# A change to a kernel

A Trainium2 kernel in Tile. Each change is traced through the code before it is run; then its result is given, and at the end why.

## The inputs

From the reference program:

~~~python
D_MODEL = 1024
BATCH = 1
SEQ = 256
DEPTH = 2
N_A_LAYERS = DEPTH // 2
N_B_LAYERS = DEPTH - N_A_LAYERS
D_FF = 2816
A_HEADS = 8
A_KEY_DIM = 128
A_VAL_DIM = D_MODEL // A_HEADS
A_FORGET_DIM = A_HEADS * A_KEY_DIM
A_VAL_WIDTH = A_HEADS * A_VAL_DIM
A_IN_WIDTH = 2 * A_FORGET_DIM + 2 * A_VAL_WIDTH
A_CHUNK = 64
B_WINDOWS = (128, 512, 2048)
B_DILATIONS = (1, 4, 16)
B_GROUPS = 3
B_HEADS = 16
B_HEAD_DIM = D_MODEL // B_HEADS
B_QKV_WIDTH = B_GROUPS * B_HEADS * B_HEAD_DIM
B_BLOCK = 128
NUM_BUCKETS = 32
MAX_DISTANCE = 2048
EPS = 1e-6
N_A_LAYERS_2 = DEPTH // 2
N_B_LAYERS_2 = DEPTH - N_A_LAYERS_2
HEAD_DIM = 64
SB_HEADS = D_MODEL // HEAD_DIM
SWA_Q_HEADS = D_MODEL // HEAD_DIM
SWA_KV_HEADS = 4
SWA_GROUP = SWA_Q_HEADS // SWA_KV_HEADS
WINDOW = 128
Q_BLOCK = 128
ROPE_THETA = 10000.0
RMS_EPS = 1e-6
FFN_RES_SCALE = 0.5
_drawn_inputs = setup_inputs
def setup_inputs(seed=0):
    out = dict(first_inputs(seed))
    for name, value in second_inputs(seed + 1).items():
        if name != "x":
            out[name + "_2"] = value
    return out
def setup_inputs(seed=0):
    import zlib
    import numpy as np
    out = dict(_drawn_inputs(seed))
    spreads = {}
    factors = {'k_gain': 3.381,
     'b_q_gain': 3.607,
     'ffn1_norm_2': 6.31,
     'mix_norm_2': 4.928,
     'ffn2_norm_2': 7.312,
     'kv_norm_2': 8.0,
     'swa_sinks_2': 166.074,
     'final_norm_2': 23.987}
    for name, (base, spread) in spreads.items():
        noise = np.random.default_rng([zlib.crc32(name.encode()), seed]).standard_normal(out[name].shape)
        drawn = base * np.exp(spread * noise) if base else spread * noise
        out[name] = __import__('jax').numpy.asarray(drawn.astype(out[name].dtype))
    for name, factor in factors.items():
        out[name] = (out[name] * factor).astype(out[name].dtype)
    return out
~~~

## The kernel

This version passes the check below. Parts that the changes do not touch are left out, as marked.

~~~python
import heapq
from contextlib import ExitStack
import numpy as np
import concourse.bass as bass
import concourse.tile as tile
from concourse import mybir
from concourse._compat import with_exitstack
F32 = mybir.dt.float32
F32R = mybir.dt.float32r
I32 = mybir.dt.int32
AF = mybir.ActivationFunctionType
ALU = mybir.AluOpType
AX = mybir.AxisListType
PSUM = bass.MemoryType.PSUM
DRAM = bass.MemoryType.DRAM
P = 128
D = 1024
SEQ = 256
NT = 2
D_FF = 2816
EPS = 1e-6
NEG = -1.0e30
RAW = 5
RING = 8
STAG = 5
HOP = 0.15
HOLD = 5
PACE = (9.0, 9.0, 2.0, 1.0, 0.5, 0.5, 0.3, 0.3, 0.3)
SLK = 0.8
WINDOWS = (128, 512, 2048)
DILATIONS = (1, 4, 16)
LV = (1, 2, 4, 8, 16, 32, 64)
MASKED = 5
VW = 512
GW = 128
VD = VW + 3 * GW
MARKS = []
def _bucket(dist):
    dist = np.asarray(dist, np.int32)
    large = 16 + (np.log(np.maximum(dist, 1) / 16) / np.log(2048 / 16) * 16).astype(np.int32)
    return np.where(dist < 16, dist, np.minimum(large, 31)).astype(np.int32)
def consts():
    i = np.arange(P)
    c = {}
    c["c_ident"] = np.eye(P, dtype=np.float32)
    c["c_rev"] = np.ascontiguousarray(np.eye(P, dtype=np.float32)[:, ::-1].reshape(P, 32, 4).transpose(0, 2, 1)).reshape(P, P)
    c["c_tri"] = (i[:, None] > i[None, :]).astype(np.float32)
    keep = i[:, None] < i[None, :]
    c["c_strict"] = np.concatenate([keep.astype(np.float32), np.where(keep, 0.0, NEG).astype(np.float32)], 1)
    causal = np.where(i[None, :] <= i[:, None], 0.0, NEG)
    upper = np.where(i[None, :] > i[:, None], 0.0, NEG)
    c["c_swa"] = np.concatenate([causal, upper, causal], 1).astype(np.float32)
    lv = np.zeros((P, MASKED, 32), np.int32)
    for n, b in enumerate(LV[0:MASKED]):
        blk = i % 32 // b
        lv[:, n, :] = (blk[:, None] % 2 == 0) & (blk[None, 0:32] == blk[:, None] + 1)
    c["c_lvl"] = lv
    c["c_diag"] = (i[:, None] % 32 == i[None, 0:32]).astype(np.float32)
    dists = (np.arange(VW) - (SEQ - 1), 4 * (np.arange(GW) - 63), 4 * (np.arange(GW) - 63))
    onehot, vmask = [], []
    for dist, w, dil in zip(dists, WINDOWS, DILATIONS):
        ok = (dist >= 0) & (dist <= w) & (dist < SEQ) & (dist % dil == 0)
        bk = _bucket(np.maximum(dist, 0))
        oh = np.zeros((P, dist.size), np.float32)
        oh[bk[ok], np.nonzero(ok)[0]] = 1.0
        onehot.append(oh)
        vmask.append(np.repeat(np.where(ok, 0.0, NEG).astype(np.float32)[None], 16, 0))
    c["c_onehot"] = np.concatenate(onehot, 1)
    c["c_vmask"] = np.concatenate([vmask[0], vmask[2], vmask[1], vmask[2]], 1)
# ... lines 70 to 76 left out
class Event:
    def __init__(self):
        self.done = False
        self.waiters = []
class Sched:
    def __init__(self):
        self.now = 0.0
        self.heap = []
        self.n = 0
        self.eng = {"act": 0.0, "dve": 0.0, "pool": 0.0}
        self.extra = 0.0
        self.banks = 8
        self.bank_q = []
    def at(self, t, gen):
        self.n += 1
        heapq.heappush(self.heap, (t, self.n, gen))
    def spawn(self, gen, dt=0.0):
        self.at(self.now + dt, gen)
    def _step(self, gen):
        try:
# ... lines 97 to 99 left out
        if isinstance(w, Event):
            if w.done:
                self.at(self.now, gen)
            else:
                w.waiters.append(gen)
        elif isinstance(w, tuple):
            if not self.bank_q and self.banks >= w[0] + w[1]:
                self.banks -= w[0]
                self.at(self.now, gen)
            else:
                self.bank_q.append((w, gen))
        else:
            self.at(w, gen)
    def free(self, n=1):
        self.banks += n
        while self.bank_q and self.banks >= sum(self.bank_q[0][0]):
            w, gen = self.bank_q.pop(0)
            self.banks -= w[0]
            self.at(self.now, gen)
    def fire(self, ev, t=0.0):
        ev.done, ev.t = True, t
        for g in ev.waiters:
            self.at(self.now, g)
        ev.waiters = []
    def pe(self, cost):
        self.now += cost
        self.extra += cost
    def adv(self, dt):
        self.extra = 0.0
        start = self.now
        while self.heap and self.heap[0][0] <= start + dt + self.extra:
            t, _, g = heapq.heappop(self.heap)
            self.now = max(self.now, t)
            self._step(g)
        self.now = max(self.now, start + dt + self.extra)
    def one(self):
        assert self.heap, "nothing left to run"
        t, _, g = heapq.heappop(self.heap)
        self.now = max(self.now, t)
        self._step(g)
    def wait(self, ev):
        while not ev.done:
            self.one()
        self.until(ev.t)
    def until(self, t):
        while self.heap and self.heap[0][0] <= t:
            self.one()
        self.now = max(self.now, t)
    def take(self, n):
        while self.banks < n:
            self.one()
        self.banks -= n
    def drain(self):
        while self.heap:
            self.one()
    def op(self, eng, cost, after=0.0):
        t = max(self.eng[eng], self.now, after) + cost
        self.eng[eng] = t
        return t + HOP
    def act(self, n, extra=0.0, after=0.0):
        return self.op("act", 0.06 + n * 0.00086 + extra, after)
    def dve(self, n, fast=False, after=0.0):
        return self.op("dve", 0.12 + n * 0.00053 if fast else 0.07 + n * 0.00104, after)
    def pool(self, n, extra=0.0, after=0.0):
        return self.op("pool", 0.15 + n * 0.0022 + extra, after)
def bcast_rows(ap, n):
    return bass.AP(tensor=ap.tensor, offset=ap.offset, ap=[[0, P], [1, n]])
def mid(ap, n):
    return bass.AP(tensor=ap.tensor, offset=ap.offset, ap=[ap.ap[0], [0, n], ap.ap[1]])
def rep(ap, n):
    return bass.AP(tensor=ap.tensor, offset=ap.offset, ap=[ap.ap[0], ap.ap[1], [0, n]])
@with_exitstack
def kernel_body(ctx: ExitStack, tc: tile.TileContext, a: dict, out: bass.AP, upto=99):
    nc = tc.nc
    S = Sched()
    sb = ctx.enter_context(tc.tile_pool(name="sb", bufs=1))
    pp = ctx.enter_context(tc.tile_pool(name="pp", bufs=1, space=PSUM))
    dr = ctx.enter_context(tc.tile_pool(name="dr", bufs=1, space=DRAM))
    names = [0]
    def nm(s):
        names[0] += 1
        return f"{s}{names[0]}"
    def bank():
        return pp.tile([P, 512], F32, tag="ps", bufs=8, name=nm("ps"))
    def small(n=8, dt=F32):
        return sb.tile([P, 16], dt, tag="sm", bufs=24, name=nm("m"))
    class Phase:
        def __init__(self, n4, n2):
            self.st = ExitStack()
            self.pool = self.st.enter_context(tc.tile_pool(name=nm("ph"), bufs=1))
            self.n4, self.n2 = n4, n2
        def s4(self, dt=F32, shape=(P, 1024)):
            return self.pool.tile(list(shape), dt, tag="s4", bufs=self.n4, name=nm("s"))
        def s2(self, dt=F32, shape=(P, 512)):
            return self.pool.tile(list(shape), dt, tag="s2", bufs=self.n2, name=nm("h"))
        def own(self, shape, dt=F32, bufs=1):
            n = nm("o")
            return self.pool.tile(list(shape), dt, tag=n, bufs=bufs, name=n)
        def close(self):
            self.st.close()
    class Rows:
        def __init__(self, parts):
            self.parts = parts
        def __getitem__(self, key):
            return self.parts[key[1] // 4][:, key[1] % 4, key[2]]
    x = sb.tile([P, NT, D], F32, name="x")
    ident = sb.tile([P, P], F32, name="ident")
    mhalf = sb.tile([P, 16], F32, name="mhalf")
    xkv_d = dr.tile([NT, P, D], F32, name="xkv_d")
    vec_d = dr.tile([16, VD], F32, name="vec_d")
    table = [None]
    def act(o, i, f, **kw):
        if f in (AF.Exp, AF.Ln) and table[0] != "le":
            nc.scalar.preload_act_table_set("natural_log_exp_and_others")
            table[0] = "le"
            S.act(0, 1.25)
        elif f == AF.Silu and table[0] != "silu":
            table[0] = "silu"
            S.act(0, 1.25)
        nc.scalar.activation(o, i, f, **kw)
# ... lines 220 to 223 left out
    def emit_dma(n):
        u, j = divmod(n, 2)
        t = sb.tile([P, 1024], F32, tag="raw", bufs=RAW, name=nm("raw"))
        nk, parts = units[u]
        nk //= 2
        v = t[:].rearrange("p (k f) -> p k f", k=nk)
        for lo, hi, src in parts:
            nc.sync.dma_start(out=v[:, :, lo:hi], in_=src[:, j * nk:(j + 1) * nk, :])
        raws[n] = t
    def emit_split(s):
        r = raws.pop(s)
        hi = sb.tile([P, 1024], F32R, tag="hi", bufs=RING, name=nm("hi"))
        lo = sb.tile([P, 1024], F32R, tag="lo", bufs=RING, name=nm("lo"))
        nc.scalar.copy(hi[:], r[:])
        w = S.dve(1024, after=S.act(1024))
        nc.vector.tensor_tensor(out=lo[:], in0=r[:], in1=hi[:].bitcast(F32), op=ALU.subtract)
        split[s] = (hi, lo, w)
        pump_dma()
    def pump_dma(ahead=RAW):
        while state["dma"] < 2 * len(units) and state["dma"] < state["split"] + ahead:
            emit_dma(state["dma"])
            state["dma"] += 1
    def can_split():
        return state["split"] < 2 * len(units) and state["split"] < state["undone"] + RING
    def next_split():
        state["split"] += 1
        emit_split(state["split"] - 1)
# ... lines 251 to 264 left out
    def get(s):
        while s not in split:
            next_split()
        hi, lo, w = split[s]
        S.until(w)
        return hi, lo
    def done(s, count=1):
        for i in range(count):
            del split[s - i]
        state["undone"] = s + 1
        S.spawn(pump(), 0.4 if count == 1 else 0.8)
    def in_chunk(w, pieces):
        for k0 in (0, 4):
            parts = []
            o = 0
            for c0, n in pieces:
                parts.append((o, o + n, w[k0 * P:(k0 + 4) * P, c0:c0 + n].rearrange("(k p) f -> p k f", p=P)))
                o += n
            units.append((4, parts))
    def in_quarter(w, c0):
        units.append((8, [(0, 256, w[:, c0:c0 + 256].rearrange("(k p) f -> p k f", p=P))]))
    def out_units(w, nk):
        for k0 in range(0, nk, 2):
            units.append((2, [(0, 1024, w[k0 * P:(k0 + 2) * P, :].rearrange("(k p) f -> p k f", p=P))]))
    def cursor():
        return 2 * len(units)
    BOTH = (0, 1)
# ... lines 292 to 309 left out
    def stagger(n, head, tail):
        head = min(head, n)
        tail = min(tail, n - head)
        order = [(i, t, BOTH) for t in range(NT) for i in range(head)]
        order += [(i, t, BOTH) for i in range(head, n - tail) for t in range(NT)]
        return order + [(i, t, (h,)) for t in range(NT) for h in BOTH for i in range(n - tail, n)]
    def late(n, a, b):
        order = [(i, 0, BOTH) for i in range(a)] + [(i, 1, BOTH) for i in range(b)]
        order += [(i, 0, (h,)) for h in BOTH for i in range(a, n)]
        return order + [(i, 1, (h,)) for h in BOTH for i in range(b, n)]
    def new_xT():
        return (sb.tile([P, 8, SEQ], F32R, tag="xT", bufs=2, name=nm("xh")),
                sb.tile([P, 8, SEQ], F32R, tag="xT", bufs=2, name=nm("xl")),
                [(Event(), Event()) for _ in range(NT)])
    def tok(t):
        return slice(t * P, (t + 1) * P)
    def gemm_in(s0, chunks, xT, on_chunk, head=0, width=512, on_step=None):
# ... lines 327 to 329 left out
        def step(i, t, hs, hi, lo):
            c, q = divmod(i, nq)
            xh, xl, ready = xT(c)
            S.wait(ready[t][q * per // 4])
            if q == 0:
                S.take(1)
# ... lines 336 to 348 left out
    def gemm_ws(s0, xT, on_chunk):
        xh, xl, ready = xT
        for t in range(NT):
            for h in range(2):
                S.wait(ready[t][h])
        S.take(2)
        bk = (bank(), bank())
        for q in range(4):
# ... lines 357 to 371 left out
            S.adv(1.28)
    def gemm_out(s0, nk, lhs, ready, finish, order=None):
        banks = {}
        def step(k, t, hs, hi, lo):
            S.wait(ready(k, t))
            if t not in banks:
                S.take(2)
# ... lines 379 to 390 left out
    def split_T(src, hi_dst, lo_dst, ev=None):
        n = len(src)
        yield (1, 0)
        ps = bank()
        for i in range(n):
            nc.tensor.transpose(ps[:, i * P:(i + 1) * P], src[i], ident[:])
        S.pe(0.11 * n)
        yield S.now + HOP
        yield from split_ps(ps[:, 0:n * P].rearrange("p (k t) -> p k t", k=n), n * P, hi_dst, lo_dst, ev)
        S.free()
    def split_ps(v, n, hi_dst, lo_dst, ev=None):
        nc.scalar.copy(hi_dst, v)
        w = S.act(n)
        nc.vector.tensor_tensor(out=lo_dst, in0=v, in1=hi_dst.bitcast(F32), op=ALU.subtract)
        w = S.dve(n, after=w)
        if ev is not None:
            S.fire(ev, w)
        yield w
    def load_all(pairs, ev, dt=6.0):
        def co():
            for o, i in pairs:
                nc.sync.dma_start(out=o, in_=i)
            S.fire(ev)
            return
            yield
        S.spawn(co(), dt)
    def load_gain(ap, queue=nc.sync):
        g = sb.tile([P, D], F32, tag="gain", bufs=2, name=nm("gain"))
        queue.dma_start(out=g[:], in_=bcast_rows(ap, D))
        return g
    def rstd_of(ss, n, count):
        r = small()
        nc.gpsimd.tensor_scalar(out=r[:, 0:n], in0=ss, scalar1=1.0 / count, scalar2=EPS,
                                op0=ALU.mult, op1=ALU.add)
        nc.gpsimd.tensor_tensor(out=r[:, 0:n], in0=r[:, 0:n], in1=mhalf[:, 0:n], op=ALU.pow)
        S.pool(8)
        return r, S.pool(8, 0.2 + 0.17 * n)
    def norm_half(t, h, r, g):
        xn = sb.tile([P, 512], F32, tag="xn", bufs=3, name=nm("xn"))
        c = slice(h * 512, (h + 1) * 512)
        nc.vector.scalar_tensor_tensor(out=xn[:], in0=x[:, t, c], scalar=r[:, 0:1], in1=g[:, c],
                                       op0=ALU.mult, op1=ALU.mult)
        return xn, S.dve(512)
    def norm_T(t, r, g, xT):
        xh, xl, ready = xT
        for h in range(2):
            xn, w = norm_half(t, h, r, g)
            yield w
            k = slice(4 * h, 4 * h + 4)
            S.spawn(last_T(split_T([xn[:, i * P:(i + 1) * P] for i in range(4)],
                                   xh[:, k, tok(t)], xl[:, k, tok(t)], ready[t][h]), t, h))
    def last_T(gen, t, h):
        yield from gen
        if t == NT - 1 and h == 1:
            state["hold"] = 0
# ... lines 446 to 470 left out
        def fin(t, h, ps):
            if t == 0 and h == 0:
                state["hold"] = 1
            c = slice(h * 512, (h + 1) * 512)
            nc.vector.scalar_tensor_tensor(out=x[:, t, c], in0=ps[:], scalar=scale, in1=x[:, t, c],
                                           op0=ALU.mult, op1=ALU.add)
            yield S.dve(512)
            if fns:
                yield from sumsq(t, h, fns, ps)
            else:
                S.free()
        return fin
    def to_xT(gain_ap, queue=nc.sync):
        g = load_gain(gain_ap, queue)
        box = []
        def fn(t, r):
            if not box:
                box.append(None)
            if xT_box[0] is None:
                xT_box[0] = new_xT()
            yield from norm_T(t, r, g, xT_box[0])
        xT_box = [None]
        return (0, fn), xT_box
    def ffn_units(w_in, w_out, kv=None):
        s0 = cursor()
        for c in range(5):
            in_chunk(w_in, [(c * 512, 512)])
            in_chunk(w_in, [(D_FF + c * 512, 512)])
            if c == 0 and kv is not None:
                in_chunk(kv, [(0, 512)])
        in_chunk(w_in, [(5 * 512, 256), (D_FF + 5 * 512, 256)])
        out_units(w_out, 22)
        return s0
    def wait_box(box, t=0):
        while box[0] is None:
            S.one()
        return box[0]
# ... lines 508 to 510 left out
        ph = Phase(12, 5)
# ... lines 512 to 549 left out
        def lhs(k, t):
            gh, gl = gT[k // 4]
            return gh[:, k % 4, tok(t)], gl[:, k % 4, tok(t)]
        gemm_out(s0, 22, lhs, lambda k, t: g_ready[k // 4, t], residual(0.5, fns()))
        ph.close()
    def hgrn2_units():
        s0 = cursor()
        w = a["a_w_in"][0]
        for c0 in (1024, 0, 1536, 512, 2048, 2560, 3072, 3584):
            in_chunk(w, [(c0, 512)])
        out_units(a["a_w_out"][0], 8)
        return s0
    def hgrn2(s0, box, fns):
        ph = Phase(15, 8)
# ... lines 564 to 567 left out
        loaded = Event()
# ... lines 569 to 593 left out
        Q, K, PR = {}, {}, {}
        q_ready = [Event(), Event()]
        f_ready = [Event(), Event()]
        V = [None, None]
        v_ready = {(c, t): Event() for c in range(2) for t in range(NT)}
        GS = {}
# ... lines 600 to 602 left out
        def on_q(qd):
            def fn(bk):
                q = ph.s4()
                for i in range(2):
                    act(q[:, i * 512:(i + 1) * 512], bk[i][:], AF.Silu)
                    S.free()
                    S.act(512)
                Q[qd] = q
                yield S.act(0)
                S.fire(q_ready[qd])
            return fn
        def chain(qd, bk):
            yield lb_ready
            K[qd], PR[qd] = ph.s4(), ph.s4()
            t2 = ph.s4()
            left = [0, 1]
            for i in range(2):
                S.spawn(chain_half(qd, i, bk[i], K[qd], PR[qd], t2, left))
# ... lines 621 to 672 left out
        def on_v(c, t, ps):
            if V[t] is None:
                V[t] = ph.s4()
            nc.scalar.copy(V[t][:, c * 512:(c + 1) * 512], ps[:])
            S.free()
            yield S.act(512)
            S.fire(v_ready[c, t])
# ... lines 680 to 699 left out
        def levels(qd):
# ... lines 701 to 713 left out
            def scores(lt, rt, b):
                ps = bank()
                n = max(b, 32)
                for i in range(8):
                    for s0 in range(0, P, 32 if b < 32 else 2 * b):
                        t0 = s0 if b < 32 else s0 + b
                        nc.tensor.matmul(ps[s0:s0 + n, i * n:(i + 1) * n], lt[:, i * P + s0:i * P + s0 + n],
                                         rt[:, i * P + t0:i * P + t0 + n], start=True, stop=True)
                S.pe(8 * (0.15 if b < 32 else 0.11))
                return ps
            def blocks(ps, n):
                return ps[:, 0:8 * n].rearrange("p (i t) -> p i t", i=8)
            def spread(n, r, c, src):
                nc.scalar.copy(sd[r, :].rearrange("p (i t) -> p i t", i=8)[:, :, c], src)
                S.act(8 * n)
# ... lines 729 to 750 left out
            def halves(s, b):
                v = s[:].rearrange("p (n two b) -> p n two b", two=2, b=b)
                return v[:, :, 0, :], v[:, :, 1, :]
            def total(b):
                last = halves(p, b)[0][:, :, b - 1:b]
                return bass.AP(tensor=last.tensor, offset=last.offset, ap=[last.ap[0], last.ap[1], [0, b]])
            def prepare(b):
# ... lines 758 to 769 left out
                return ek, eq, w, S.act(512)
            for n, b in enumerate(LV + (P,)):
                if b == 1:
                    eq = ph.s2(F32, (P, 512, 1))
                    act(eq[:], halves(p, 1)[1], AF.Exp)
                    w = S.act(512)
                    yield w
                    nc.gpsimd.tensor_tensor(out=halves(qt, 1)[1], in0=halves(q, 1)[1], in1=eq[:], op=ALU.mult)
                    w = S.pool(512, after=w)
                else:
                    ek, eq, w, w2 = factors
                    yield min(w, w2)
                    nc.gpsimd.tensor_tensor(out=halves(qt, b)[1], in0=halves(q, b)[1], in1=eq[:], op=ALU.mult)
                    w = S.pool(512, after=w)
                    nc.vector.tensor_tensor(out=halves(kt, b)[0], in0=halves(k, b)[0], in1=ek[:], op=ALU.mult)
                    w = max(w, S.dve(512, after=w2))
# ... lines 786 to 789 left out
                if b < P:
                    yield w
                    yield (1, 1)
                    pend.append((n, scores(kt if b > 1 else k, qt, b)))
                    yield S.now
            yield max(w, S.dve(0), S.act(0))
            yield (1, 1)
            ps = bank()
            for h in range(4):
                nc.tensor.matmul(ps[:, h * P:(h + 1) * P], kt[:, h * SEQ:h * SEQ + P],
                                 qt[:, h * SEQ + P:(h + 1) * SEQ], start=True, stop=True)
            S.pe(4 * 0.218)
            yield S.now
            nc.scalar.copy(so[:], ps[:])
            S.free()
            w = S.act(512)
            S.fire(turn[qd + 1])
            for t in range(NT):
                yield v_ready[qd, t]
            for t in range(NT):
                yield (1, 1)
                ps = bank()
                for h in range(4):
                    e = slice((4 * qd + h) * P, (4 * qd + h + 1) * P)
                    o = ps[:, h * P:(h + 1) * P]
                    if t == 0:
                        nc.tensor.matmul(o, sd[:, h * SEQ:h * SEQ + P], V[0][:, e], start=True, stop=True)
                    else:
                        nc.tensor.matmul(o, so[:, h * P:(h + 1) * P], V[0][:, e], start=True, stop=False)
                        nc.tensor.matmul(o, sd[:, h * SEQ + P:(h + 1) * SEQ], V[1][:, e], start=False, stop=True)
                S.pe(4 * 0.218 * (1 + t))
                S.spawn(head_out(qd, t, ps), 0.05)
                yield w
        def head_out(qd, t, ps):
# ... lines 824 to 835 left out
            for h in range(4):
                e = slice(h * P, (h + 1) * P)
                nc.vector.scalar_tensor_tensor(out=o[:, e], in0=ps[:, e], scalar=r[:, h:h + 1], in1=gs[:, e],
                                               op0=ALU.mult, op1=ALU.mult)
# ... lines 840 to 842 left out
            if qd not in oT:
                oT[qd] = (ph.s4(F32R, (P, 4, SEQ)), ph.s4(F32R, (P, 4, SEQ)))
            oh, ol = oT[qd]
            yield from split_T([o[:, i * P:(i + 1) * P] for i in range(4)], oh[:, :, tok(t)], ol[:, :, tok(t)])
            S.fire(o_ready[qd, t])
        S.spawn(lower_bounds())
        xT = wait_box(box)
        gemm_in(s0, 1, lambda c: xT, on_f0, head=4)
        S.spawn(levels(0))
        S.spawn(levels(1))
        gemm_ws(s0 + 4, xT, on_q(0))
        gemm_ws(s0 + 8, xT, lambda bk: chain(1, bk))
        gemm_ws(s0 + 12, xT, on_q(1))
        gemm_in(s0 + 16, 2, lambda c: xT, on_v)
        gemm_in(s0 + 24, 2, lambda c: xT, on_g)
        def lhs(k, t):
            oh, ol = oT[k // 4]
            return oh[:, k % 4, tok(t)], ol[:, k % 4, tok(t)]
        gemm_out(s0 + 32, 8, lhs, lambda k, t: o_ready[k // 4, t], residual(1.0, fns()), late(8, 4, 4))
        ph.close()
    def sb_units():
        s0 = cursor()
        w = a["sb_w_qkv_2"][0]
        for c in ("v0", 0, 1, "v1", 2, 3):
            if c == "v0":
                in_chunk(w, [(2048, 512)])
            elif c == "v1":
                in_chunk(w, [(2560, 512)])
            else:
                in_chunk(w, [(c * 256, 256), (1024 + c * 256, 256)])
        out_units(a["sb_w_o_2"][0], 8)
        return s0
    def stick(s0, box, fns):
        ph = Phase(8, 10)
        tri = ph.own([P, P])
        strict = ph.own([P, 2, P])
        loaded = Event()
        load_all([(tri[:], a["c_tri"]), (strict[:], a["c_strict"].rearrange("p (a b) -> p a b", a=2))], loaded)
        ones = ph.own([P, P])
        nc.gpsimd.memset(ones[:], 1.0)
        V = [ph.s4(), ph.s4()]
        v_ready = {(c, t): Event() for c in range(2) for t in range(NT)}
        oT = {}
        o_ready = [Event() for _ in range(8)]
        def on_v(c):
            def fn(_, t, ps):
                nc.scalar.copy(V[t][:, c * 512:(c + 1) * 512], ps[:])
                S.free()
                yield S.act(512)
                S.fire(v_ready[c, t])
            return fn
        def on_qk(qd):
            def fn(bk):
                qT, kT = ph.s2(F32, (P, 2, SEQ)), ph.s2(F32, (P, 2, SEQ))
                act(qT[:].rearrange("p a t -> p (a t)"), bk[0][:], AF.Copy, scale=0.125)
                S.act(512)
                S.free()
                nc.vector.tensor_copy(kT[:].rearrange("p a t -> p (a t)"), bk[1][:])
                yield max(S.dve(512), S.act(0))
                S.free()
                for pr in range(2):
                    S.spawn(pair(qd, pr, qT, kT), 3.0 * pr)
            return fn
        def pair(qd, pr, qT, kT):
            yield loaded
            yield (2, 2)
            z = (bank(), bank())
            for e in range(2):
                r = slice(64 * e, 64 * e + 64)
                nc.tensor.matmul(z[e][:, 0:SEQ], kT[r, pr, 0:P], qT[r, pr, :], start=True, stop=True)
                nc.tensor.matmul(z[e][:, SEQ:384], kT[r, pr, P:SEQ], qT[r, pr, P:SEQ], start=True, stop=True)
            S.pe(1.3)
            yield S.now
            lg = ph.s4(F32, (P, 2, 384))
            for e in range(2):
                act(lg[:, e, :], z[e][:, 0:384], AF.Abs)
                S.act(384)
            act(lg[:], lg[:], AF.Exp, scale=-1.0)
            S.act(768)
            act(lg[:], lg[:], AF.Ln, bias=1.0)
            yield S.act(768)
            lb = ph.s4(F32, (P, 2, 384))
            lm = ph.s4(F32, (P, 2, 384))
            for e in range(2):
                nc.vector.scalar_tensor_tensor(out=lm[:, e, :], in0=z[e][:, 0:384], scalar=0.0, in1=lg[:, e, :],
                                               op0=ALU.max, op1=ALU.add)
                S.dve(384)
            w = S.dve(0)
            for e in range(2):
                nc.vector.scalar_tensor_tensor(out=lb[:, e, :], in0=z[e][:, 0:384], scalar=0.0, in1=lg[:, e, :],
                                               op0=ALU.min, op1=ALU.subtract)
                S.dve(384)
                S.free()
            yield w
            def diag(s):
                v = s[:].rearrange("p e (c t) -> p e c t", c=3)
                return v[:, :, 0, :], v[:, :, 2, :]
            for v in diag(lm):
                nc.gpsimd.tensor_tensor(out=v, in0=v, in1=mid(strict[:, 0, :], 2), op=ALU.mult)
                w = S.pool(256)
            for v in diag(lb):
                nc.gpsimd.tensor_tensor(out=v, in0=v, in1=mid(strict[:, 1, :], 2), op=ALU.add)
                S.pool(256)
            yield w
            yield (2, 2)
            sf = (bank(), bank())
            for e in range(2):
                nc.tensor.matmul(sf[e][:, 0:384], tri[:], lm[:, e, :], start=True, stop=False)
                nc.tensor.matmul(sf[e][:, P:SEQ], ones[:], lm[:, e, SEQ:384], start=False, stop=True)
            S.pe(1.75)
            yield max(S.now, S.pool(0))
            for e in range(2):
                nc.vector.tensor_tensor(out=lb[:, e, :], in0=lb[:, e, :], in1=sf[e][:, 0:384], op=ALU.subtract)
                S.dve(384)
                S.free()
            yield S.dve(0)
            act(lb[:], lb[:], AF.Exp)
            yield S.act(768)
            for t in range(NT):
                yield v_ready[qd // 2, t]
            yield (1, 2)
            ps = bank()
            for e in range(2):
                h = 4 * qd + 2 * pr + e
                r = slice(64 * e, 64 * e + 64)
                c = slice(64 * h, 64 * h + 64)
                nc.tensor.matmul(ps[r, 0:SEQ], V[0][:, c], lb[:, e, 0:SEQ], start=True, stop=False)
                nc.tensor.matmul(ps[r, P:SEQ], V[1][:, c], lb[:, e, SEQ:384], start=False, stop=True)
            S.pe(1.3)
            yield S.now
            oh, ol = ph.own([P, SEQ], F32R), ph.own([P, SEQ], F32R)
            yield from split_ps(ps[:, 0:SEQ], SEQ, oh[:], ol[:])
            S.free()
            oT[2 * qd + pr] = (oh, ol)
            S.fire(o_ready[2 * qd + pr])
        xT = wait_box(box)
        gemm_in(s0, 1, lambda c: xT, on_v(0), head=4)
        gemm_ws(s0 + 4, xT, on_qk(0))
        gemm_ws(s0 + 8, xT, on_qk(1))
        gemm_in(s0 + 12, 1, lambda c: xT, on_v(1))
        gemm_ws(s0 + 16, xT, on_qk(2))
        gemm_ws(s0 + 20, xT, on_qk(3))
        def lhs(k, t):
            return oT[k][0][:, tok(t)], oT[k][1][:, tok(t)]
        gemm_out(s0 + 24, 8, lhs, lambda k, t: o_ready[k], residual(1.0, fns()), late(8, 6, 4))
        ph.close()
    SWA = {}
    def load_rope():
        cs = SWA["ph"].own([P, NT, 64])
        sn = SWA["ph"].own([P, NT, 64])
        nc.gpsimd.dma_start(out=cs[:], in_=a["c_cos"].rearrange("(t p) d -> p t d", p=P))
        nc.gpsimd.dma_start(out=sn[:], in_=a["c_sin"].rearrange("(t p) d -> p t d", p=P))
        SWA["rope"] = (cs, sn)
    def rotary(t, src, n, dst, tmp):
        cs, sn = SWA["rope"]
        nc.vector.tensor_tensor(out=dst, in0=src, in1=mid(cs[:, t, :], n), op=ALU.mult)
        S.dve(64 * n)
        for o, i in ((0, 32), (32, 0)):
            nc.vector.tensor_tensor(out=tmp[:, :, o:o + 32], in0=src[:, :, i:i + 32],
                                    in1=mid(sn[:, t, o:o + 32], n), op=ALU.mult)
            S.dve(32 * n)
        nc.vector.tensor_tensor(out=dst, in0=dst, in1=tmp, op=ALU.add)
        return S.dve(64 * n)
    def swa_kv():
        SWA["ready"] = [Event(), Event()]
        g = load_gain(a["kv_norm_2"])
        operand = [None]
        opened = Event()
        box = []
        def fn(t, r):
            yield opened
            if operand[0] is None:
                ph = box[0]
                operand[0] = (Rows([ph.s4(F32R, (P, 4, SEQ)) for _ in range(2)]),
                              Rows([ph.s4(F32R, (P, 4, SEQ)) for _ in range(2)]),
                              [(Event(), Event()) for _ in range(NT)])
            xh, xl, ready = operand[0]
            for h in range(2):
                xn, w = norm_half(t, h, r, g)
                yield w
                yield from split_T([xn[:, i * P:(i + 1) * P] for i in range(4)],
                                   xh.parts[h][:, :, tok(t)], xl.parts[h][:, :, tok(t)], ready[t][h])
        def open_(ph):
            box.append(ph)
            load_rope()
            SWA["k"] = SWA["ph"].own([P, 4, SEQ])
            SWA["v"] = SWA["ph"].own([P, NT, 256])
            S.fire(opened)
        def on_chunk(t, ps):
            ph = box[0]
            kT, V = SWA["k"], SWA["v"]
            k2 = ph.s2(F32, (P, 4, 2, 64))
            tmp = ph.s2(F32, (P, 4, 64))
            nc.scalar.copy(V[:, t, :], ps[:, 256:512])
            S.act(256)
            w = rotary(t, ps[:, 0:256].rearrange("p (h d) -> p h d", h=4), 4, k2[:, :, 0, :], tmp[:])
            S.free()
            yield w
            nc.gpsimd.tensor_copy(k2[:, :, 1, :], k2[:, :, 0, :])
            yield S.pool(256)
            yield (1, 1)
            pt = bank()
            for h in range(4):
                nc.tensor.transpose(pt[:, h * P:(h + 1) * P], k2[:, h, :, :].rearrange("p a d -> p (a d)"), ident[:])
            S.pe(0.44)
            yield S.now
            nc.scalar.copy(kT[:, :, tok(t)], pt[:].rearrange("p (h s) -> p h s", h=4))
            S.free()
            yield S.act(512)
            S.fire(SWA["ready"][t])
        return (8.0, fn), (on_chunk, open_, operand)
    def swa_units():
        s0 = cursor()
        for j in range(4):
            in_quarter(a["swa_w_q_2"][0], 256 * j)
        out_units(a["swa_w_o_2"][0], 8)
        return s0
    def swa(s0, box, fns):
        ph = Phase(8, 18)
        mask = ph.own([P, 384])
        sink = ph.own([P, 16])
        loaded = Event()
        load_all([(mask[:], a["c_swa"]), (sink[:], bcast_rows(a["swa_sinks_2"][0], 16))], loaded, 4.0)
        qT = {c: ph.s2(F32, (P, 2, SEQ)) for c in range(4)}
        q_ready = {(c, t): Event() for c in range(4) for t in range(NT)}
# ... lines 1068 to 1089 left out
            def each(heads=range(2)):
                for e in heads:
                    for t, cc in ((0, slice(0, P)), (1, slice(P, 384))):
                        yield pr[2 * u + e], t, cc, slice(2 * e + t, 2 * e + t + 1)
# ... lines 1094 to 1164 left out
            def hd(s, e):
                return s[:].rearrange("p (a e) t -> p a e t", e=2)[:, :, e, :]
# ... lines 1167 to 1178 left out
            def ta(s):
                return s[:].rearrange("p a t s -> p t a s")
# ... lines 1181 to 1188 left out
        def lhs(k, t):
            return oT[k // 2][0][:, k % 2, t, :], oT[k // 2][1][:, k % 2, t, :]
# ... lines 1191 to 1194 left out
        ph = Phase(1, 1)
# ... lines 1196 to 1216 left out
    def save_kv():
        g = load_gain(a["kv_norm"])
        rev = sb.tile([P, P], F32, name="rev")
        nc.gpsimd.dma_start(out=rev[:], in_=a["c_rev"])
        def fn(t, r):
            for h in range(2):
# ... lines 1223 to 1231 left out
                o = sb.tile([P, 512], F32, tag="xn", bufs=3, name=nm("xo"))
# ... lines 1233 to 1240 left out
        def c(g, qd):
            return g * 1024 + qd * 256
        for kind, qd in DIL_ORDER:
# ... lines 1244 to 1252 left out
    DIL_ORDER = [("q01", 0), ("k01", 0), ("q2", 0), ("k2", 0), ("v0", 0), ("v1", 0), ("v2", 0), ("k01", 1), ("q01", 1),
                 ("q01", 2), ("k01", 2), ("q2", 2), ("k2", 2), ("v0", 2), ("v1h", 2), ("v2h", 2), ("k01", 3),
                 ("q01", 3), ("v1h", 3), ("v2h", 3)]
    def dilated(s0, box, fns):
        ph = Phase(6, 8)
# ... lines 1258 to 1260 left out
        def kv_slot():
            return ph.pool.tile([P, 4, SEQ], F32R, tag="kv", bufs=4, name=nm("kv"))
# ... lines 1263 to 1295 left out
        ready = {}
        def ev(*key):
            return ready.setdefault(key, Event())
        def on_qk(kind, qd):
            isq = kind[0] == "q"
            gains = qg if isq else kg
# ... lines 1302 to 1341 left out
            return fn
        def on_v(kind, qd):
            g, half = int(kind[1]), qd // 2
            n, h0 = (4, 4 * (qd % 2)) if kind[2:] == "h" else (8, 0)
# ... lines 1346 to 1367 left out
        def load_bias(h):
            b = ph.pool.tile([P, NT, 3 * P], F32, tag="bias", bufs=2, name=nm("bias"))
            v = vec_d[:]
            for e in range(2):
                r = slice(64 * e, 64 * e + 64)
                nc.sync.dma_start(out=b[r, :, 0:SEQ], in_=bass.AP(
                    tensor=v.tensor, offset=v.offset + h * VD + e, ap=[[4, 64], [2, NT], [1, SEQ]]))
                for t in range(NT):
                    nc.sync.dma_start(out=b[r, t, SEQ:3 * P], in_=bass.AP(
                        tensor=v.tensor, offset=v.offset + h * VD + VW + e * GW, ap=[[1, 64], [GW, 2], [1, 64]]))
            bias[h] = b
# ... lines 1379 to 1382 left out
        def softmax(h):
# ... lines 1384 to 1410 left out
            p = ph.pool.tile([P, NT, 3 * P], F32, tag="p", bufs=3, name=nm("p"))
            for t in range(NT):
                def r4(ap, order):
                    return ap.rearrange(order, r=4)
# ... lines 1415 to 1441 left out
        def values(qd, j):
            half = qd // 2
            pT = []
            for e in range(2):
# ... lines 1446 to 1448 left out
                s = ph.pool.tile([P, 3, SEQ], F32, tag="pT", bufs=2, name=nm("pT"))
# ... lines 1450 to 1464 left out
                S.fire(used[h])
                pT.append(s)
            if j == 0:
                for t in range(NT):
# ... lines 1469 to 1474 left out
            for t in range(NT):
                for e in range(2):
                    nc.tensor.matmul(ot[64 * e:64 * e + 64, 0:SEQ], V0[half, t][:, hh + e, :], pT[e][:, t, :],
                                     start=(t == 0), stop=False)
            for r in range(4):
                for e in range(2):
                    c = slice(64 * r, 64 * r + 64)
                    nc.tensor.matmul(ot[64 * e:64 * e + 64, c], VR[half, r][:, hh + e, :], pT[e][:, 2, c],
                                     start=False, stop=(r == 3))
            S.pe(1.6)
            yield S.now + HOP
            of = ph.pool.tile([P, SEQ], F32, tag="of", bufs=6, name=nm("of"))
            nc.scalar.copy(of[:], ot[:, 0:SEQ].rearrange("p (r i) -> p i r", r=4))
            S.free()
            yield S.act(SEQ)
            S.spawn(put_o(2 * qd + j, of))
        kv_over = [Event(), Event()]
        parts = {}
        def put_o(n, of):
            yield kv_over[n // 4]
            if n // 4 not in parts:
                parts[n // 4] = (kv_slot(), kv_slot())
            oh, ol = (s[:, n % 4, :] for s in parts[n // 4])
            nc.scalar.copy(oh, of[:])
            yield S.act(SEQ)
            nc.vector.tensor_tensor(out=ol, in0=of[:], in1=oh.bitcast(F32), op=ALU.subtract)
            yield S.dve(SEQ)
            S.fire(o_ready[n])
        def all_values():
            for qd in range(4):
                for j in range(2):
                    yield from values(qd, j)
                S.fire(quad_done[qd])
        S.spawn(load_kvT(), 4.0)
        for h in range(16):
            S.spawn(softmax(h), 0.01 * h)
        S.spawn(all_values())
        xT = wait_box(box)
        last_kv = max(i for i, (kind, qd) in enumerate(DIL_ORDER) if kind[0] != "q")
        s1 = s0
        for i, (kind, qd) in enumerate(DIL_ORDER):
            fn = (on_v if kind[0] == "v" else on_qk)(kind, qd)
            op = xT if kind[0] == "q" else kv_op
            width = 256 if kind[2:] == "h" else 512
            nq = width // 128
            def over(step, t):
                if i == last_kv and t == NT - 1 and step in (nq // 2 - 1, nq - 1):
                    S.fire(kv_over[step // (nq // 2)])
            gemm_in(s1, 1, lambda c: op, lambda c, t, ps: fn(t, ps), head=4 if i == 0 else 0, width=width,
                    on_step=over)
            s1 += nq
        def lhs(k, t):
            oh, ol = parts[k // 4]
            return oh[:, k % 4, tok(t)], ol[:, k % 4, tok(t)]
        gemm_out(s1, 8, lhs, lambda k, t: o_ready[k], residual(1.0, fns()), late(8, 6, 4))
        ph.close()
    with tc.manual_schedule():
        ng = a["norm_gain"]
        nc.gpsimd.memset(mhalf[:], -0.5)
        nc.sync.dma_start(out=x[:, 0, :], in_=a["x"][0, tok(0)])
        nc.gpsimd.dma_start(out=ident[:], in_=a["c_ident"])
        def fw(l, j):
            return a["ffn_w_in"][l, j], a["ffn_w_out"][l, j]
        def fw2(n, l, **kw):
            return a[f"ffn{n}_w_in_2"][l], a[f"ffn{n}_w_out_2"][l]
        steps = [
            ("ffn", ng[0, 0], lambda: ffn_units(*fw(0, 0))),
            ("hgrn2", ng[0, 1], hgrn2_units),
            ("ffn", ng[0, 2], lambda: ffn_units(*fw(0, 1))),
            ("ffn", ng[1, 0], lambda: ffn_units(*fw(1, 0))),
            ("dilated", ng[1, 1], dil_units),
            ("ffn", ng[1, 2], lambda: ffn_units(*fw(1, 1))),
            ("ffn", a["ffn1_norm_2"][0], lambda: ffn_units(*fw2(1, 0))),
            ("stick", a["mix_norm_2"][0], sb_units),
            ("ffn", a["ffn2_norm_2"][0], lambda: ffn_units(*fw2(2, 0))),
            ("ffn_kv", a["ffn1_norm_2"][1], lambda: ffn_units(*fw2(1, 1), kv=a["kv_w_2"])),
            ("swa", a["mix_norm_2"][1], swa_units),
            ("ffn", a["ffn2_norm_2"][1], lambda: ffn_units(*fw2(2, 1))),
        ][:upto + 1]
        starts = [f() for _, _, f in steps]
        fn, nxt = to_xT(steps[0][1], nc.scalar)
        pump_dma(2)
        nc.sync.dma_start(out=x[:, 1, :], in_=a["x"][0, tok(1)])
        pump_dma()
        S.spawn(pump(), 8.0)
        def start(t):
            for h in range(2):
                yield (1, 0)
                yield from sumsq(t, h, [fn], bank())
        S.spawn(start(0), 4.5)
        S.spawn(start(1), 9.0)
        if len(steps) > 4:
            S.spawn(bias_rows(), 30.0)
        kv2 = None
        for n, (kind, _, _) in enumerate(steps):
            box = nxt
            nb = {}
            MARKS.append((kind, names[0]))
            def fns():
                if n + 1 == len(steps):
                    if upto < 12:
                        return []
                    g = load_gain(a["final_norm_2"])
                    def fin(t, r):
                        for h in range(2):
                            xn, w = norm_half(t, h, r, g)
                            yield w
                            nc.sync.dma_start(out=out[0, tok(t), h * 512:(h + 1) * 512], in_=xn[:])
                    return [(0, fin)]
                f, nb["box"] = to_xT(steps[n + 1][1])
                fl = [f]
                if n + 1 == 3:
                    fl.append(save_kv())
                if steps[n + 1][0] == "ffn_kv":
                    f2, nb["kv"] = swa_kv()
                    fl.append(f2)
                return fl
            if kind == "ffn":
                ffn(starts[n], box, fns)
            elif kind == "ffn_kv":
                ffn(starts[n], box, fns, kv=kv2)
            else:
                {"hgrn2": hgrn2, "stick": stick, "swa": swa, "dilated": dilated}[kind](starts[n], box, fns)
            nxt, kv2 = nb.get("box"), nb.get("kv")
        S.drain()
        if upto < 12:
            nc.sync.dma_start(out=out[0].rearrange("(t p) d -> p t d", p=P), in_=x[:])
_INS = ['x', 'norm_gain', 'ffn_w_in', 'ffn_w_out', 'a_w_in', 'a_lb_logits', 'a_out_gain', 'a_w_out', 'kv_norm',
# ... lines 1603 to 1605 left out
_OUTS = [((1, SEQ, D), 'float32')]
def kernel(**inputs):
# ... lines 1608 to 1611 left out
    from concourse.bass_utils import run_bass_kernel_spmd as _run
    nc = _bacc.Bacc("TRN2", target_bir_lowering=False, num_devices=1)
    arrays, args = {}, {}
    given = {name: _np.ascontiguousarray(inputs[name]) for name in _INS}
    for name, a in list(given.items()) + list(consts().items()):
        arrays[f"in_{name}_dram"] = a
        args[name] = nc.dram_tensor(f"in_{name}_dram", a.shape, _mybir.dt.from_np(a.dtype), kind="ExternalInput").ap()
    shape, dtype = _OUTS[0]
    dt = _mybir.dt.from_np(_np.dtype(dtype))
    out = nc.dram_tensor("out_0_dram", shape, dt, kind="ExternalOutput").ap()
# ... lines 1622 to 1626 left out
~~~

## The check

Each version is built for the chip and then run in the instruction-level simulator with its race detector on. The run must end, and the outputs must be finite and agree with the reference within bounds. A version can fail by a data race, a semaphore race, a deadlock, NaN or inf, wrong values, a read of memory that it has not written, or a refusal by the build. The simulator fills memory that was never written with NaN and refuses most reads of bytes that still belong to an earlier tile. Tile gives a tile its slot at its first write; tiles of one tag take their slots in the order in which the code first writes them, while other ready work may be reordered; a deadlock over slots is found when the kernel is built.

## Change 1, to the kernel above

~~~diff
--- before.py
+++ after.py
@@ -874,12 +874,21 @@
         return s0
     def stick(s0, box, fns):
         ph = Phase(8, 10)
-        tri = ph.own([P, P])
+        raw = ph.own([P, P])
+        tri = ph.own([P, P], F32R)
         strict = ph.own([P, 2, P])
         loaded = Event()
-        load_all([(tri[:], a["c_tri"]), (strict[:], a["c_strict"].rearrange("p (a b) -> p a b", a=2))], loaded)
-        ones = ph.own([P, P])
-        nc.gpsimd.memset(ones[:], 1.0)
+        ones = ph.own([P, P], F32R)
+        def ready():
+            got = Event()
+            load_all([(raw[:], a["c_tri"]), (strict[:], a["c_strict"].rearrange("p (a b) -> p a b", a=2))], got)
+            yield got
+            nc.gpsimd.tensor_copy(tri[:], raw[:])
+            nc.gpsimd.memset(raw[:], 1.0)
+            nc.gpsimd.tensor_copy(ones[:], raw[:])
+            yield S.pool(384)
+            S.fire(loaded)
+        S.spawn(ready())
         V = [ph.s4(), ph.s4()]
         v_ready = {(c, t): Event() for c in range(2) for t in range(NT)}
         oT = {}
@@ -944,16 +953,25 @@
                 nc.gpsimd.tensor_tensor(out=v, in0=v, in1=mid(strict[:, 1, :], 2), op=ALU.add)
                 S.pool(256)
             yield w
+            mh, ml = ph.s4(F32R, (P, 2, 384)), ph.s4(F32R, (P, 2, 384))
+            nc.scalar.copy(mh[:], lm[:])
+            yield S.act(768)
+            nc.vector.tensor_tensor(out=ml[:], in0=lm[:], in1=mh[:].bitcast(F32), op=ALU.subtract)
+            w = S.dve(768)
             yield (2, 2)
             sf = (bank(), bank())
-            for e in range(2):
-                nc.tensor.matmul(sf[e][:, 0:384], tri[:], lm[:, e, :], start=True, stop=False)
-                nc.tensor.matmul(sf[e][:, P:SEQ], ones[:], lm[:, e, SEQ:384], start=False, stop=True)
-            S.pe(1.75)
+            later = sf[0][:].rearrange("p (e t) -> p e t", e=2)[:, :, P:SEQ]
+            for i, m in enumerate((mh, ml)):
+                at = dict(start=(i == 0), stop=False)
+                nc.tensor.matmul(sf[0][:], tri[:], m[:, :, 0:SEQ], **at)
+                nc.tensor.matmul(sf[1][:, 0:SEQ], tri[:], m[:, :, SEQ:384], start=(i == 0), stop=(i == 1))
+                nc.tensor.matmul(later, ones[:], m[:, :, SEQ:384], start=False, stop=(i == 1))
+            S.pe(0.9)
             yield max(S.now, S.pool(0))
-            for e in range(2):
-                nc.vector.tensor_tensor(out=lb[:, e, :], in0=lb[:, e, :], in1=sf[e][:, 0:384], op=ALU.subtract)
-                S.dve(384)
+            for o, c in ((sf[0][:], slice(0, SEQ)), (sf[1][:, 0:SEQ], slice(SEQ, 384))):
+                nc.vector.tensor_tensor(out=lb[:, :, c], in0=lb[:, :, c], in1=o.rearrange("p (e t) -> p e t", e=2),
+                                        op=ALU.subtract)
+                S.dve(2 * (c.stop - c.start))
                 S.free()
             yield S.dve(0)
             act(lb[:], lb[:], AF.Exp)
~~~

### Trace

1. Hunks in order.
   - Setup: adds `raw` [P,P] F32, makes `tri` and `ones` F32R, and adds a coroutine `ready()`. It loads `raw` and `strict`, copies `raw` to `tri`, overwrites `raw` with 1.0, copies it to `ones`, and fires `loaded`.
   - Pair: adds tiles `mh`, `ml` in tag `s4` (8 slots of 4096 bytes; each uses 2·384·4 = 3072).
   - Matmuls: four float32 ones become six F32R ones. Banks are repacked: `sf[0]` holds query columns 0..255 of both heads, `sf[1]` holds the third block of both.
   - Subtraction: goes by column range instead of by head.

2. Can a pair read `tri`, `ones` or `strict` before they are written? `pair` begins with `yield loaded`. `ready` fires `loaded` only after emitting all three Pool instructions, and it resumes from `yield got`, which `load_all` fires after emitting both DMAs. Code order is therefore DMA, copy, memset, copy, matmul, and Tile derives the dependences. The name `ready` is local to `stick`, where the other uses are `v_ready` and `o_ready`. Closed by `S.fire(loaded)`.

3. Does `memset(raw)` destroy the triangle before `tri` has it? The copy to `tri` reads `raw` first, and Tile tracks the write-after-read and then the read-after-write into `ones`. Each Pool instruction covers the same 128 partitions, so every Q7 core reads only partitions it wrote itself. 0 and 1 survive rounding exactly. Pool touches only SBUF here. Closed.

4. SBUF growth is `raw` alone, 512 bytes per partition; `tri` and `ones` keep their size and `s4` its slot size. Small, so no sum.

5. Splitting. `mh` is a ScalarE copy of `lm` to F32R. `ml = lm - mh.bitcast(F32)` on VectorE has the same form as `emit_split`. Both SBUF inputs start at partition 0. Is `lm` final? The Pool multiplies by `strict` precede in code, and Tile orders them. The middle block `[:, :, P:SEQ]` needs no mask, being wholly causal. Rounding both parts leaves an error far below a single rounding, and `tri`/`ones` are exact.

6. PSUM shapes. `sf[0][:]` is 512 fp32, exactly one 2 KiB bank; the moving operand `m[:, :, 0:SEQ]` has 2·256 = 512 elements in e, t order. `sf[1][:, 0:SEQ]` takes 2·128 = 256. `later` is offset 128, step 256, count 2, inner 128, so columns 128..255 and 384..511, matching `m[:, :, SEQ:384]` in order. A two-dimensional output beside a three-dimensional moving operand has equal counts; ScalarE in `nc.scalar.copy(of[:], ot...)` is given unequal ranks of equal size, but the builder's matmul test is not printed, so some doubt stays.

7. Accumulation flags. i=0: the first matmul starts in `sf[0]`, clearing the bank and setting all 512 columns; the second starts in `sf[1]`, another bank; `later` adds without start. i=1: all three add. Does a start erase a partial sum? Each bank gets one start, its first matmul, as the Trainium skill's PSUM page requires. `stop` is never set on the full-width matmul of `sf[0]`, but `later`, the last matmul into that bank, sets it at i=1, and that page says `last_mm` has no observable effect on hardware. Closed.

8. Algebra. The old code gave block 0 = tri·lm0, block 1 = tri·lm1 + ones·lm2, block 2 = tri·lm2 per head. The new code gives blocks 0 and 1 in `sf[0]` (`ones` part into block 1 only) and block 2 in `sf[1]`. Subtraction: `lb[:, :, 0:256]` meets `sf[0]` viewed [2,256], and `lb[:, :, 256:384]` meets `sf[1]` viewed [2,128]. Values match. Each VectorE instruction has a single PSUM input. `S.free()` runs twice, balancing `(2, 2)`.

9. Names: `for o, c` in the pair reuses `c`, later reassigned as `c = slice(64 * h, ...)`. `w = S.dve(768)` is not yielded, so the matmul may be emitted while `ml` is still being computed. Tile makes PE wait.

10. Slots of `s4`: V holds two, leaving six. Can pairs exhaust them with releases that come later in code? Live tiles of one pair at its yields: after Ln 1 (`lg`); after the min/max block 2, because `lg`'s last reader has been emitted; after `mh` 3; after `ml` again 3, since `lm` is finished; after the `sf` matmuls 1; after the value matmuls 0. Transients are 3 while `lb`/`lm` are written and 4 at `ml`.
   - First trip: pairs A and B of quad 0, 3.0 apart. B holds at most 2 when A allocates `ml`: 4+2 = 6, which fits.
   - Middle: the quad 1 pairs follow a whole `gemm_ws`. Then A is typically down to `lb`, B at 3, C at 1 or 2: about 6. If C's `lb`/`lm` transient meets B at 3 and A at 1, the count is 7; the VectorE write then waits for A's `lb`, whose remaining readers are on ScalarE (Exp) and PE once A's subtraction has been issued, so that wait need not be a cycle.
   - Last: quad 3 follows quad 2 the same way, with `v1` between quads 1 and 2 to drain.

11. Are the waits longer through banks? `sf` needs four free; the GEMM holds two and another pair's `z` two, which still leaves four of eight. ScalarE gains about 0.72 and VectorE about 0.9 per pair, so backlog grows while `S.until(w)` in `get` slows the GEMM along with it. The exact order depends on lines of `gemm_ws` and `pump` left out, so the slot count cannot be fully closed; no certain cycle appears in the printed lines.

12. Races: `mh`, `ml`, both `sf` banks, `raw`, `tri` and `ones` are all pool tiles, so Tile orders accesses, same-bank PE and VectorE accesses included. V's late readers are untouched.

13. Weighing. Values, flags, initialization and operands hold. The riskiest new access is the first write of `ml` in tag `s4`, covered by the early end of `lg` and `lm` within six free slots. A slot deadlock is possible but not shown, and a builder refusal of a mixed-rank matmul is less likely. The forecast is a pass, with deadlock as the main alternative.

Verdict before the run: it passes the check (chance of passing: 74 in 100).

### Result

The version deadlocked.

~~~text
DeadlockException: Deadlock detected!
Tile raw2478_13071 (needed by I-13072, InstDMACopy from kernel.py::231) is waiting for a slot of tag 'raw' of pool 'sb' (bufs=5); all of that tag's slots are held by raw2410_12726, raw2417_12762, raw2422_12786, raw2428_12815, raw2447_12926.
Tile s2461_12996 (needed by I-13004, InstTensorTensor from kernel.py::959) is waiting for a slot of tag 's4' of pool 'ph2268' (bufs=8); all of that tag's slots are held by s2273_11961, s2274_11962, s2432_12864, s2454_12963, s2455_12964, s2458_12989, s2459_12990, s2460_12995.
If the tiles on a line above must be live at the same time, raise bufs= for their tag or give some of them another tag.
  line 1640, in kernel: with _tile.TileContext(nc) as tc:
~~~

## Trying a fix

Line 959 is the write of `ml`. On the `s4` line, `s2273` and `s2274` are `V`. Consecutive creation numbers make `s2460` and `s2461` one pair's `mh` and `ml`, `s2454`/`s2455` likely its `lb`/`lm`, and `s2458`/`s2459` a later pair's. `s2432` is likely an older pair's `lb`, whose value matmuls come later in code. That is 2 + 1 + 3 + 2 = 8 held, and `ml` is the ninth; `lm` is freed only after `ml` is written. The `raw` line likely follows, as splits queue behind the stalled engine. The change added `mh` and `ml` but kept `Phase(8, 10)`; step 10 never counted this mix. The repair must supply a ninth slot and margin for the next pair's split. More slots leave the order of the code alone, unlike moved yields.

~~~diff
--- before.py
+++ after.py
@@ -874,5 +874,5 @@
         return s0
     def stick(s0, box, fns):
-        ph = Phase(8, 10)
+        ph = Phase(11, 10)
         raw = ph.own([P, P])
         tri = ph.own([P, P], F32R)
~~~

The time model ignores slots, so the order stays and `ml` finds one of eleven. When the later pair splits, 2 + 1 + 3 + 4 = 10 still fit. Three slots add 12288 bytes, bringing the phase to about 84480 per partition; the printed tiles of `dilated` alone take 84992, so space should suffice. Remaining risks are three pairs bunching beyond eleven, a tile left out that takes space, and a value or race fault that the deadlock hid. Chance of passing: 85 in 100.

The patched version passed the check.

The run confirms that eleven slots end the deadlock, with all values and races passing; nothing was run on a chip. It does not show the fewest slots that would do, nor who owned s2432, s2458 and s2459, which the try marks likely. The patch cures the fault: the split stays whole and no order is added. It gives up 12288 bytes per partition of SBUF. The printed lines show no second place to mend.

## Why change 1 failed

A slot returns only after all readers of its tile, so `bufs` must cover the tiles of every open pair whose last readers stand behind the write that waits. Likely such readers were queued behind the blocked subtraction on VectorE, or behind the `tri` matmuls on TensorE. The exact order rests on lines of `gemm_ws` and `pump` that are left out, so the closed cycle is inferred; the full `s4` tag and the waiting write of `ml` are reported. Before the change the matmuls read `lm` itself, so a pair held two tiles at that point and six slots were enough.

On a chip. The build stops while the instructions are being ordered, so no program exists and nothing reaches a chip.

The trace in hindsight. Step 10 reached the place and let it go. It found six slots for pairs and, at a third pair's `lb`/`lm` write in the middle trip, a count of "7", one too many. It closed with "that wait need not be a cycle", which assumed that the remaining readers of the older `lb` were ahead of the blocked work, and no queue was listed to show it. In the middle trip it also never set a pair writing `ml`, at four, against two others holding two and one.

Step 13 was false too: the first write of `ml` is not covered by the end of `lm`, which that very write reads, nor by six free slots.

The printed code gave the warning: `ph = Phase(8, 10)` unchanged, two more tiles per pair, and `S.spawn(pair(qd, pr, qT, kT), 3.0 * pr)` overlapping pairs while the yields rationed PSUM banks and not `s4` slots. The patched version keeps `w = S.dve(768)` without a yield and passes, so that line needed no repair.

To carry over. When a change adds tiles to a shared tag inside overlapping coroutines, add up the tag's live tiles at each first write, across all open pairs and with what the phase itself holds, here `V`. If the count passes `bufs`, list the readers that free a slot and check that none is queued behind the blocked write or behind work that waits on it, directly or through another engine.
